# A change to a kernel

A Trainium2 kernel in Tile. Each change is traced through the code before it is run; then its result is given, and at the end why.

## The inputs

From the reference program:

~~~python
D_MODEL = 1024
BATCH = 1
SEQ = 1024
DEPTH = 1
DEC_BATCH = 8
DEC_SEQ = 1
PAST_LEN = 2048
PAGE_SIZE = 128
MIX_WIDTH = 2 * D_MODEL
SSD_WIDTH = MIX_WIDTH // 2
SSD_HEAD_DIM = 64
SSD_HEADS = SSD_WIDTH // SSD_HEAD_DIM
SSD_GROUPS = 4
SSD_HEADS_PER_GROUP = SSD_HEADS // SSD_GROUPS
SSD_STATE = 128
SSD_CHUNK = 128
CONV_W = 4
CONV_DIM = SSD_WIDTH + 2 * SSD_GROUPS * SSD_STATE
ATT_WIDTH = MIX_WIDTH // 4
ATT_HEAD_DIM = 64
ATT_HEADS = ATT_WIDTH // ATT_HEAD_DIM
DILATED_PAIRS = ((128, 1), (512, 4), (2048, 16))
MAX_WINDOW = 2048
ATT_BLOCK = 128
ROPE_THETA = 500000.0
ROPE_DIM = ATT_HEAD_DIM // 4
MEM_LEN = 256
CROSS_WIDTH = MIX_WIDTH // 4
CROSS_HEADS = 4
CROSS_HEAD_DIM = CROSS_WIDTH // CROSS_HEADS
NORM_EPS = 1e-6
N_IN = 2 * SSD_WIDTH + 2 * SSD_GROUPS * SSD_STATE + SSD_HEADS + 4 * ATT_WIDTH + 2 * CROSS_WIDTH
kernel_name = 'hymba_ssd_dilated_swa_memxattn_step'
F32 = jnp.float32
~~~

The reference program's inputs, by name, type and shape:

~~~text
x_prompt: float32 [1, 1024, 1024]
x_sample: float32 [8, 1, 1024]
mem_prompt: float32 [1, 256, 1024]
cache_win_k: float32 [1, 8, 2048, 8, 64]
cache_win_v: float32 [1, 8, 2048, 8, 64]
cache_mem_k: float32 [1, 8, 256, 4, 128]
cache_mem_v: float32 [1, 8, 256, 4, 128]
state_conv: float32 [1, 8, 3, 2048]
state_ssm: float32 [1, 8, 16, 64, 128]
pos_sample: int32 [8, 1]
ln_g: float32 [1, 1024]
w_in: float32 [1, 1024, 6160]
conv_w: float32 [1, 4, 2048]
conv_b: float32 [1, 2048]
dt_bias: float32 [1, 16]
a_log: float32 [1, 16]
d_skip: float32 [1, 16]
ssd_norm_g: float32 [1, 1024]
mem_norm_g: float32 [1, 1024]
w_mem_kv: float32 [1, 1024, 1024]
w_out: float32 [1, 2048, 1024]
final_norm_g: float32 [1024]
~~~

## The kernel

This version passes the check below. Parts that the changes do not touch are left out, as marked.

~~~python
import math
from collections import deque
from contextlib import ExitStack
import numpy as np
import concourse.bass as bass
import concourse.tile as tile
from concourse import mybir
from concourse._compat import with_exitstack
F32 = mybir.dt.float32
F32R = mybir.dt.float32r
I32 = mybir.dt.int32
AF = mybir.ActivationFunctionType
ALU = mybir.AluOpType
AX = mybir.AxisListType
PSUM = bass.MemoryType.PSUM
DRAM = bass.MemoryType.DRAM
P = 128
D = 1024
S = 1024
NB = 8
NT = S // P
KT = D // P
TOK = S + NB
CH = TOK // 3
EPS = 1e-6
BIG = 1.0e30
HUGE = 3.0e38
C_Z, C_X, C_B, C_C, C_DT = 0, 1024, 2048, 2560, 3072
C_Q, C_K, C_V, C_GA, C_QC, C_GC = 3088, 3600, 4112, 4624, 5136, 5648
@with_exitstack
def hybrid_step(ctx: ExitStack, tc: tile.TileContext, i, o, dbg=None):
    nc = tc.nc
    PE, ACT, DVE, POOL, SP = nc.tensor, nc.scalar, nc.vector, nc.gpsimd, nc.sync
    const = ctx.enter_context(tc.tile_pool(name="const", bufs=1))
    dram = ctx.enter_context(tc.tile_pool(name="dram", bufs=1, space=DRAM))
    phase = {}
    def psum_phase(name, **bufs):
        if phase:
            phase["guard"].__exit__(None, None, None)
        phase["guard"] = tc.tile_pool(name="psum" + name, bufs=1, space=PSUM, reuse_waits="tile")
        phase["pool"], phase["bufs"] = phase["guard"].__enter__(), bufs
    def bank(tag, name):
        return phase["pool"].tile([P, 512], F32, tag=tag, name=name, bufs=phase["bufs"][tag])
    psum_phase("A", acc=4, tp=2, o=2)
    def load(name, shape, dt=F32, src=None, pool=const):
        t = pool.tile(shape, dt, tag=name, name=name)
        SP.dma_start(t, i[name] if src is None else src)
        return t
    def as32(ap):
        return ap.bitcast(F32)
    def split(h, l, src, hi=ACT, lo=POOL, mid=None):
        if hi is ACT:
            ACT.copy(h, src)
        else:
            hi.tensor_copy(h, src)
        lo.tensor_tensor(l, src, as32(h), op=ALU.subtract)
    ident = load("ident", [P, P])
    identr = const.tile([P, P], F32R, tag="identr", name="identr")
    ACT.copy(identr, ident)
    nhalf = const.tile([P, 1], F32, tag="nhalf", name="nhalf")
    POOL.memset(nhalf, -0.5)
    def rstd(out, ss, n, scale, eps):
        POOL.tensor_scalar(out, ss, scale, eps, op0=ALU.mult, op1=ALU.add)
        POOL.tensor_tensor(out, out, nhalf[:n], op=ALU.pow)
    guards = {}
    def open_pool(name, side="left"):
        guards[name] = tc.tile_pool(name=name, bufs=1, side=side, reuse_waits="tile")
        return guards[name].__enter__()
    def close_pool(*names):
        for name in names:
            guards.pop(name).__exit__(None, None, None)
# ... lines 72 to 74 left out
    def add(name, prepare, work):
        fill.append([name, prepare, work, None])
    def spend(ns):
        now[0] += ns
        for b in list(background):
            if now[0] >= b[0]:
                wait = next(b[1], None)
                if wait is None:
                    background.remove(b)
                else:
                    b[0] = now[0] + wait
# ... lines 86 to 99 left out
    def until(name):
        while name not in finished:
            if not step():
                assert name in finished, name
    def drain():
        while step():
            pass
    def drive(main, ratio):
        owed = 0.0
        for ns in main:
            owed += -ns if ns < 0 else ns * ratio
            if ns > 0:
                spend(ns)
            while owed > 0:
                ns = step()
                if not ns:
                    owed = 0.0
                owed -= ns
    def later(ns, work):
        background.append([now[0] + ns, work])
    def settle():
        while background:
            b = min(background)
            now[0] = max(now[0], b[0])
            spend(0)
    small = ctx.enter_context(tc.tile_pool(name="small", bufs=1))
    sm_ = lambda shape, tag: small.tile(shape, F32, tag=tag, name=tag)
# ... lines 127 to 129 left out
    cat_d = dram.tile([2, NT, P, 8, P], F32, tag="cat_d", name="cat_d")
    z_d = dram.tile([8, P, S], F32, tag="z_d", name="z_d")
    hp_ = open_pool("hpool", "right")
    hTh = hp_.tile([P, KT, TOK], F32R, tag="hTh", name="hTh")
    hTl = hp_.tile([P, KT, TOK], F32R, tag="hTl", name="hTl")
# ... lines 135 to 139 left out
    def wpiece(name, src, n, dst=None):
        raw = wp_.tile([P, 2, 512], F32, tag="raw", name="raw_" + name, bufs=3)
        for ap, off in src:
            SP.dma_start(raw[:, :, off:off + ap.shape[1]], ap.rearrange("(k p) n -> p k n", p=P))
        h = wp_.tile([P, 2, 512], F32R, tag="wh", name="wh_" + name, bufs=6)
        l = wp_.tile([P, 2, 512], F32R, tag="wl", name="wl_" + name, bufs=6)
        split(h[:, :, :n], l[:, :, :n], raw[:, :, :n], lo=DVE)
        return h, l
    def wslot(name, cols, w=None):
        w = i["w_in"] if w is None else w
        out = []
        for j in range(4):
            off, src = 0, []
            for c0, n in cols:
                src.append((w[256 * j:256 * j + 256, c0:c0 + n], off))
                off += n
            out.append(wpiece(f"{name}{j}", src, off))
        return out
    def tok_major(ps, slot, xh, xl, n=512):
        for kt in range(KT):
            wh, wl = (t[:, kt % 2, :n] for t in slot[kt // 2])
            a, b = xh(kt), xl(kt)
            PE.matmul(ps, lhsT=a, rhs=wh, start=(kt == 0), stop=False)
            PE.matmul(ps, lhsT=a, rhs=wl, start=False, stop=False)
            PE.matmul(ps, lhsT=b, rhs=wh, start=False, stop=(kt == KT - 1))
    def fslot(name, c0, n=P, w=None):
        raw = w2_.tile([P, KT, P], F32, tag="fraw", name="raw_" + name, bufs=2)[:, :, :n]
        SP.dma_start(raw, (i["w_in"] if w is None else w)[:, c0:c0 + n].rearrange("(k p) n -> p k n", p=P))
        h = w2_.tile([P, KT, P], F32R, tag="fwh", name="wh_" + name, bufs=2)[:, :, :n]
        l = w2_.tile([P, KT, P], F32R, tag="fwl", name="wl_" + name, bufs=2)[:, :, :n]
        split(h, l, raw)
        return h, l
    q_d = dram.tile([S, 512], F32, tag="q_d", name="q_d")
    def gain(name, pool):
        t = pool.tile([P, D], F32, tag="gain", name=name)
        SP.dma_start(t, i[name].unsqueeze(0).to_broadcast([P, D]))
        return t
    def norm_T(pool, name, src, n, g, dh, dl):
        x = pool.tile([P, D], F32, tag="x", name="x_" + name, bufs=2)[:n]
        SP.dma_start(x, src)
        xs = pool.tile([P, D], F32, tag="xs", name="xs_" + name, bufs=2)[:n]
        ss = pool.tile([P, 1], F32, tag="ss", name="ss_" + name, bufs=2)[:n]
        ACT.activation(xs, x, AF.Square, accum_out=ss)
        rs = pool.tile([P, 1], F32, tag="rs", name="rs_" + name, bufs=2)[:n]
# ... lines 184 to 193 left out
    def rope(out, x, n, c, s, eng):
        t = xp_.tile([P, 4, 8, 8], F32, tag="ropet", name="ropet", bufs=2)[:n]
        cb, sb = (v.unsqueeze(1).to_broadcast([n, 8, 8]) for v in (c, s))
        x1, x2 = x[:, :, 0:8], x[:, :, 8:16]
        eng.tensor_tensor(t[:, 0], x1, cb, op=ALU.mult)
        eng.tensor_tensor(t[:, 1], x2, sb, op=ALU.mult)
        eng.tensor_tensor(t[:, 2], x2, cb, op=ALU.mult)
        eng.tensor_tensor(t[:, 3], x1, sb, op=ALU.mult)
        eng.tensor_tensor(out[:, :, 0:8], t[:, 0], t[:, 1], op=ALU.subtract)
        eng.tensor_tensor(out[:, :, 8:16], t[:, 2], t[:, 3], op=ALU.add)
    pos = load("pos_sample", [NB, 1], I32, pool=xc_)
    inv = load("inv", [NB, 8], src=i["inv"].unsqueeze(0).to_broadcast([NB, 8]), pool=xc_)
    posf = xc_.tile([NB, 1], F32, tag="posf", name="posf")
    DVE.tensor_copy(posf, pos)
    ang = xc_.tile([NB, 8], F32, tag="ang", name="ang")
    DVE.tensor_scalar(ang, inv, posf, None, op0=ALU.mult)
    turn = xc_.tile([NB, 8], F32, tag="turn", name="turn")
    turni = xc_.tile([NB, 8], I32, tag="turni", name="turni")
# ... lines 212 to 214 left out
    red = xc_.tile([NB, 8], F32, tag="red", name="red")
# ... lines 216 to 220 left out
    for sign in (1.0, -1.0):
        over = xc_.tile([NB, 8], F32, tag=f"over{sign}", name="over")
# ... lines 223 to 225 left out
    sin_s = xc_.tile([NB, 8], F32, tag="sin_s", name="sin_s")
    cos_s = xc_.tile([NB, 8], F32, tag="cos_s", name="cos_s")
    halfpi = xc_.tile([NB, 1], F32, tag="halfpi", name="halfpi")
    POOL.memset(halfpi, math.pi / 2)
    ACT.activation(sin_s, red, AF.Sin)
    neg = xc_.tile([NB, 8], F32, tag="neg", name="neg")
# ... lines 232 to 234 left out
    def norm_chunk(T):
        cs = slice(T * P, T * P + P) if T < NT else slice(S, TOK)
        src = i["x_prompt"][cs] if T < NT else i["x_sample"]
        norm_T(xp_, f"{T}", src, cs.stop - cs.start, ln_g, hTh[:, :, cs], hTl[:, :, cs])
    norm_chunk(0)
    qs_d = dram.tile([NB, 512], F32, tag="qs_d", name="qs_d")
    for name, c0, out, row in (("q", C_Q, q_d, qs_d), ("k", C_K, o["win_k"], o["win_k_s"]), ("v", C_V, o["win_v"], o["win_v_s"])):
        slot = wslot(name, [(c0, 512)])
        for T in range(NT + 1):
            if name == "q" and T < NT:
                norm_chunk(T + 1)
            n = P if T < NT else NB
            cs = slice(T * P, T * P + n)
            ps = bank("acc", f"{name}{T}")[:n]
            tok_major(ps, slot, lambda kt: hTh[:, kt, cs], lambda kt: hTl[:, kt, cs])
            t = xp_.tile([P, 512], F32, tag="qkv", name=f"{name}sb{T}", bufs=2)[:n]
            DVE.tensor_copy(t, ps)
            if name != "v":
                c, s = (cos[:, T], sin[:, T]) if T < NT else (cos_s, sin_s)
                v = t.rearrange("p (h d) -> p h d", h=8)
                rope(v, v, n, c, s, POOL)
            SP.dma_start(out[cs] if T < NT else row, t)
    def memory_kv():
        mth = xp_.tile([P, KT, 256], F32R, tag="mth", name="mth")
        mtl = xp_.tile([P, KT, 256], F32R, tag="mtl", name="mtl")
        mem_g = gain("mem_norm_g", xp_)
        for m in range(2):
            ms = slice(m * P, (m + 1) * P)
            norm_T(xp_, f"m{m}", i["mem_prompt"][ms], P, mem_g, mth[:, :, ms], mtl[:, :, ms])
        for f in range(8):
            wh, wl = fslot(f"m{f}", P * f, w=i["w_mem_kv"])
            ps = bank("acc", f"mem{f}")[:, :256]
            for kt in range(KT):
                PE.matmul(ps, lhsT=wh[:, kt], rhs=mth[:, kt], start=(kt == 0), stop=False)
                PE.matmul(ps, lhsT=wl[:, kt], rhs=mth[:, kt], start=False, stop=False)
                PE.matmul(ps, lhsT=wh[:, kt], rhs=mtl[:, kt], start=False, stop=(kt == KT - 1))
            t = xp_.tile([P, 256], F32, tag="mkv", name=f"mkv{f}", bufs=2)
            DVE.tensor_copy(t, ps)
            SP.dma_start(o["mem_k" if f < 4 else "mem_v"][:, f % 4], t)
    memory_kv()
    close_pool("xpool", "xcpool", "wpool")
    def feature_tile(name, c0, done, m=P):
        def work(wh, wl):
            for c in range(3):
                ps = bank("acc", f"{name}_{c}")[:m, :CH]
                cs = slice(c * CH, (c + 1) * CH)
                for kt in range(KT):
                    PE.matmul(ps, lhsT=wh[:, kt], rhs=hTh[:, kt, cs], start=(kt == 0), stop=False)
                    PE.matmul(ps, lhsT=wl[:, kt], rhs=hTh[:, kt, cs], start=False, stop=False)
                    PE.matmul(ps, lhsT=wh[:, kt], rhs=hTl[:, kt, cs], start=False, stop=(kt == KT - 1))
                    if kt == KT - 1:
                        done(ps, c, cs)
                    yield 437.0
        add(name, lambda: fslot(name, c0, m), lambda slot: work(*slot))
    def gate(acc_of, kt, gs, name):
        def done(ps, c, cs):
            t = gp_.tile([P, CH], F32, tag="gt", name=f"gt_{name}{c}", bufs=2)
            g = gp_.tile([P, CH], F32, tag="gg", name=f"gg_{name}{c}", bufs=2)
            ACT.activation(t, ps, AF.Tanh, scale=0.5)
            DVE.scalar_tensor_tensor(g, t, 1.0, ps, op0=ALU.add, op1=ALU.mult)
            n = min(cs.stop, S) - cs.start
            acc = acc_of()
            v = acc[:, cs.start:cs.start + n]
            DVE.scalar_tensor_tensor(v, v, 0.5, g[:, :n], op0=ALU.mult, op1=ALU.mult)
            if n < CH:
                POOL.tensor_scalar(gs, g[:, n:], 0.5, None, op0=ALU.mult)
                SP.dma_start(cat_d[0, :, :, kt].rearrange("t p n -> p t n"), acc.rearrange("p (t n) -> p t n", n=P))
        return done
    def z_tile(f):
        zs_ = []
        def done(ps, c, cs):
            if c == 0:
                zs_.append(gp_.tile([P, S], F32, tag="z", name=f"z{f}"))
            z = zs_[0]
            t = gp_.tile([P, CH], F32, tag="gt", name=f"tz{f}{c}", bufs=2)
            ACT.activation(t, ps, AF.Tanh, scale=0.5)
            n = min(cs.stop, S) - cs.start
            DVE.scalar_tensor_tensor(z[:, cs.start:cs.start + n], t[:, :n], 1.0, ps[:, :n], op0=ALU.add, op1=ALU.mult)
            if n < CH:
                DVE.scalar_tensor_tensor(zs[:, f], t[:, n:], 1.0, ps[:, n:], op0=ALU.add, op1=ALU.mult)
                SP.dma_start(z_d[f], z)
        feature_tile(f"z{f}", C_Z + P * f, done)
    def sample_attention(b_, name, H, sets, q_rows, rows_k, rows_v, scale, new, out):
        hd, R = 512 // H, NB * H
        t_ = lambda shape, tag, bufs=1: b_.tile(shape, F32, tag=tag, name=tag + name, bufs=bufs)
        sc = t_([P, sets, NB, H], "sc")
        for b in range(NB):
            qb = t_([P, 512], "qb")
            SP.dma_start(qb, q_rows[b:b + 1].to_broadcast([P, 512]))
            for s_ in range(sets):
                kt, pr = t_([P, 512], "kt", 3), t_([P, 512], "pr", 2)
                SP.dma_start(kt, rows_k(b, s_))
                POOL.tensor_tensor(pr, kt, qb, op=ALU.mult)
                DVE.tensor_reduce(sc[:, s_, b], pr.rearrange("p (h d) -> p h d", h=H), axis=AX.X, op=ALU.add)
        yield 1300.0 * sets * NB + 4000
        W = sets * P + (NB if new else 0)
        st = t_([R, W], "st")
        for s_ in range(sets):
            tp = bank("tp", f"sT{name}{s_}")
            PE.transpose(tp[:R, :P], sc[:, s_].rearrange("p b h -> p (b h)"), ident)
            DVE.tensor_copy(st[:, s_ * P:(s_ + 1) * P], tp[:R, :P])
        if new:
# ... lines 337 to 362 left out
        tp = bank("tp", f"sP{name}")
# ... lines 364 to 371 left out
        om = [t_([P, 512], "pr", 2) for _ in range(2)]
        order = [(g, s_, c) for g in range(2) for s_ in range(sets) for c in range(4)]
        tiles = {}
        def load_v(n):
            if n < len(order):
                g, s_, c = order[n]
                tiles[n] = t_([P, 512], "kt", 3)
                SP.dma_start(tiles[n], rows_v(4 * g + c, s_))
        for n in range(3):
            load_v(n)
        yield 3000.0
        for n, (g, s_, c) in enumerate(order):
            b, rr = 4 * g + c, slice(32 * c, 32 * c + H)
            if s_ == 0 and c == 0:
                POOL.memset(om[g], 0.0)
                ob = bank("o", f"so{name}{g}")
            PE.matmul(ob[rr], lhsT=pt[:, s_, b * H:(b + 1) * H], rhs=tiles.pop(n), start=(s_ == 0),
                      stop=(s_ == sets - 1 and not new), skip_group_check=True)
            load_v(n + 3)
            if s_ == sets - 1:
                if new:
                    PE.matmul(ob[rr], lhsT=pt[:NB, sets, b * H:(b + 1) * H], rhs=vn, start=False, stop=True, skip_group_check=True)
                DVE.tensor_tensor(om[g][rr], ob[rr], hm[rr], op=ALU.mult)
            yield 1200.0
        yield 2000.0
        fo = bank("tp", f"sfo{name}")
        for g in range(2):
            for f in range(4):
                PE.matmul(fo[:, (f * 2 + g) * 4:(f * 2 + g) * 4 + 4], lhsT=om[g][:, f * P:(f + 1) * P], rhs=sb4, start=True, stop=True, skip_group_check=True)
        DVE.tensor_copy(out, fo[:, :32].rearrange("p (f b) -> p f b", b=NB))
    psum_phase("B", acc=2, sc=2, tp=2, o=2)
    wk, wv, ck, cv = (i["cache_" + n] for n in ("win_k", "win_v", "mem_k", "mem_v"))
    dil = (1, 4, 16)
    win = lambda a: lambda b, s_: a[b, 2048 - 128 * dil[s_]:2048:dil[s_]]
    ca_ = [open_pool("cacc"), open_pool("cacc01")]
    sa_ = open_pool("saw")
    later(0, sample_attention(sa_, "w", 8, 3, qs_d, win(wk), win(wv), 0.125, (o["win_k_s"], o["win_v_s"], 3.0), oAs))
    cp_ = open_pool("cpool")
    CS = 128 ** -0.5
    mkh = cp_.tile([P, 4, 256], F32R, tag="mkh", name="mkh")
    mkl = cp_.tile([P, 4, 256], F32R, tag="mkl", name="mkl")
    mvs = cp_.tile([P, 2, 4, P], F32, tag="mvs", name="mvs")
    q_c, cacc = {}, {}
    def q_tile(c):
        def done(ps, n, cs):
            if n == 0:
                q_c[c] = [cp_.tile([P, S], F32R, tag=t, name=f"{t}{c}", bufs=2) for t in ("qch", "qcl")]
            qh, ql = q_c[c]
            e = min(cs.stop, S) - cs.start
            split(qh[:, cs.start:cs.start + e], ql[:, cs.start:cs.start + e], ps[:, :e], lo=DVE)
            if e < CH:
                DVE.tensor_copy(qcs[:, c], ps[:, e:])
        feature_tile(f"qc{c}", C_QC + P * c, done)
    def cross_attention():
        units = [(c, b, t) for c in range(4) for b in range(2) for t in range(2)]
        ps, pts, N = {}, {}, len(units)
        for n in range(N + 3):
            if n < N:
                c, b, t = units[n]
                until(f"qc{c}")
                qh, ql = q_c[c]
                sc = bank("sc", f"csc{n}")
                mx = cp_.tile([P, 3, 2], F32, tag="cmx", name=f"cmx{n}", bufs=4)
                p = ps[n] = cp_.tile([P, 2, 256], F32, tag="cp", name=f"cp{n}", bufs=4)
                for k in range(2):
                    T = 4 * b + 2 * t + k
                    v, cs = sc[:, 256 * k:256 * k + 256], slice(T * P, (T + 1) * P)
                    PE.matmul(v, lhsT=qh[:, cs], rhs=mkh[:, c], start=True, stop=False)
                    PE.matmul(v, lhsT=ql[:, cs], rhs=mkh[:, c], start=False, stop=False)
                    PE.matmul(v, lhsT=qh[:, cs], rhs=mkl[:, c], start=False, stop=True)
                DVE.tensor_reduce(mx[:, 0], sc.rearrange("p (k n) -> p k n", k=2), axis=AX.X, op=ALU.max)
                DVE.tensor_scalar(mx[:, 1], mx[:, 0], -CS, None, op0=ALU.mult)
                for k in range(2):
                    ACT.activation(p[:, k], sc[:, 256 * k:256 * k + 256], AF.Exp, scale=CS, bias=mx[:, 1, k:k + 1], accum_out=mx[:, 2, k:k + 1])
                DVE.reciprocal(mx[:, 2], mx[:, 2])
                for k in range(2):
                    DVE.tensor_scalar(p[:, k], p[:, k], mx[:, 2, k:k + 1], None, op0=ALU.mult)
                yield 640.0
            if 2 <= n < N + 2:
                c, b, t = units[n - 2]
                if t == 0:
                    pts[c, b] = cp_.tile([P, 2, 512], F32, tag="cpt", name=f"cpt{c}{b}", bufs=2)
                tp = bank("tp", f"cpT{n}").rearrange("p (m q) -> p m q", m=2)
                p = ps.pop(n - 2)
                for k in range(2):
                    for m in range(2):
                        PE.transpose(tp[:, m, k * P:(k + 1) * P], p[:, k, m * P:(m + 1) * P], ident)
                ACT.copy(pts[c, b][:, :, 256 * t:256 * t + 256], tp)
                yield 436.0
            if n >= 3 and units[n - 3][2] == 1:
# ... lines 462 to 466 left out
                if b == 0:
                    cacc[c] = ca_[c < 2].tile([P, S], F32, tag="cacc", name=f"cacc{c}", bufs=2)
                ACT.copy(cacc[c][:, 512 * b:512 * b + 512], ob)
                if b == 1:
                    finished.add(f"cross{c}")
                yield 1716.0
    def sample_cross(b_):
        qc_d = dram.tile([NB, 512], F32, tag="qc_d", name="qc_d")
        tp = bank("tp", "qcT")
        for c in range(4):
            PE.transpose(tp[:NB, c * P:(c + 1) * P], qcs[:, c], ident)
        qcr = b_.tile([NB, 512], F32, tag="qcr", name="qcr")
        DVE.tensor_copy(qcr, tp[:NB])
        SP.dma_start(qc_d, qcr)
        mem = lambda a: lambda b, s_: a[b, s_ * P:(s_ + 1) * P]
        yield from sample_attention(b_, "m", 4, 2, qc_d, mem(ck), mem(cv), CS, None, oXs)
    for c in range(4):
        q_tile(c)
    sam_ = open_pool("sam")
    for f in range(8):
        t = cp_.tile([P, 256], F32, tag="mkr", name=f"mkr{f}", bufs=2)
        SP.dma_start(t, o["mem_k" if f < 4 else "mem_v"][:, f % 4])
        if f < 4:
            split(mkh[:, f], mkl[:, f], t)
        else:
            if f == 4:
                until("qc0")
            tp = bank("tp", f"mvT{f}")
            for m in range(2):
                PE.transpose(tp[:, m * P:(m + 1) * P], t[:, m * P:(m + 1) * P], ident)
            ACT.copy(mvs[:, :, f - 4], tp[:, :256].rearrange("p (m d) -> p m d", m=2))
    gates = lambda c: feature_tile(f"gc{c}", C_GC + P * c, gate(lambda: cacc[c], 4 + c, gsX[:, c], f"x{c}"))
    for c in range(2):
        gates(c)
    def b1_main():
        started = False
        for ns in cross_attention():
            yield ns
            if not started and "qc3" in finished:
                started = True
                later(0, sample_cross(sam_))
    drive(b1_main(), 1.3)
    drain()
    settle()
    close_pool("sam", "cpool", "saw", "cacc01")
    psum_phase("B2", acc=2, sc=3, tp=2, o=1)
    ap_ = open_pool("apool")
    mask1, mask3 = load("mask1", [P, 256], pool=ap_), load("mask3", [P, P], pool=ap_)
    ml_d = dram.tile([4, 96, P], F32, tag="ml_d", name="ml_d")
    w_d = dram.tile([4, 3, 2, S], F32, tag="w_d", name="w_d")
    aacc = {}
    def window_attention(hp):
        hs = slice(hp * P, (hp + 1) * P)
        big = lambda tag, dt=F32, bufs=1: ap_.tile([P, S], dt, tag=tag, name=f"{tag}_{hp}", bufs=bufs)
        q2, kk = [big(f"q2{h}", F32R) for h in range(2)], [big(f"kk{h}", F32R) for h in range(2)]
        kl = big("kl", F32R)
        win_k, win_v = o["win_k"][:, hs], o["win_v"][:, hs]
        for c in range(2):
            rows = slice(512 * c, 512 * c + 512)
            qt = ap_.tile([P, 4, 2, 64], F32, tag="qt", name=f"qt_{hp}{c}")
            kt = ap_.tile([P, 4, 2, 64], F32, tag="kt", name=f"kt_{hp}{c}")
            SP.dma_start(qt, q_d[rows, hs].rearrange("(c p) (h d) -> p c h d", p=P, h=2))
            SP.dma_start(kt, win_k[rows].rearrange("(c p) (h d) -> p c h d", p=P, h=2))
            qs4 = ap_.tile([P, 4, 4, 64], F32R, tag="qs4", name=f"qs4_{hp}{c}")
            ks4 = ap_.tile([P, 4, 2, 2, 64], F32R, tag="ks4", name=f"ks4_{hp}{c}")
            kls = ap_.tile([P, 4, 2, 64], F32R, tag="kls", name=f"kls_{hp}{c}")
            ACT.copy(qs4[:, :, 0:4:3], qt)
            DVE.tensor_tensor(qs4[:, :, 1:3], qt, as32(qs4[:, :, 0:4:3]), op=ALU.subtract)
            ACT.copy(ks4.rearrange("p c h t d -> p (c h) t d"),
                     kt.rearrange("p c h d -> p (c h) d").unsqueeze(2).to_broadcast([P, 8, 2, 64]))
            POOL.tensor_tensor(kls, kt, as32(ks4[:, :, :, 0]), op=ALU.subtract)
            yield -3000.0
            qv, kv, lv = (t.rearrange(s) for t, s in ((qs4, "p c b d -> p c (b d)"), (ks4, "p c h t d -> p c h (t d)"), (kls, "p c h d -> p c (h d)")))
            for dst, src in ((q2[0], lambda b: qv[:, b, 0:P]), (kk[0], lambda b: kv[:, b, 0]), (kl, lambda b: lv[:, b]),
                             (q2[1], lambda b: qv[:, b, P:2 * P]), (kk[1], lambda b: kv[:, b, 1])):
                tp = bank("tp", f"qkT_{hp}{c}")
                for b in range(4):
                    PE.transpose(tp[:, b * P:(b + 1) * P].bitcast(F32R), src(b), identr)
                ACT.copy(dst[:, rows], tp)
                yield 250.0
        v1, v2, v3 = (ap_.tile([P, 8, P], F32, tag=f"v{n}", name=f"v{n}_{hp}") for n in range(3))
        SP.dma_start(v1, win_v.rearrange("(b p) d -> p b d", p=P))
        for b in range(2):
            SP.dma_start(v2[:, 4 * b:4 * b + 4], win_v[512 * b:512 * b + 512].rearrange("(p r) d -> p r d", r=4))
        SP.dma_start(v3, win_v.rearrange("(p r) d -> p r d", r=8))
        ml = ap_.tile([P, 2, 2, 3, 8], F32, tag="ml", name=f"ml_{hp}")
        acc = [big("acc1", bufs=2), big("acc2"), big("acc3")]
        aacc[hp] = acc[0]
        units = []
        for T in range(8):
            units.append((0, T, slice(128 * T, 128 * T + 128), slice(128 * max(T - 1, 0), 128 * T + 128),
                          [(v1, t) for t in range(max(T - 1, 0), T + 1)]))
        for b in range(2):
            for r in range(4):
                units.append((1, r * 2 + b, slice(512 * b + r, 512 * b + 512, 4), slice(r, 512 * b + 512, 4),
                              [(v2, 4 * t + r) for t in range(b + 1)]))
        for r in range(8):
            units.append((2, r, slice(r, S, 8), slice(r, S, 8), [(v3, r)]))
        halves = [slice(64 * h, 64 * h + 64) for h in range(2)]
        ps, pts, ob, N = {}, {}, None, len(units)
        for n in range(N + 4):
            if n < N:
                pair, u, qsl, ksl, vts = units[n]
                w = len(vts) * P
                sc = bank("sc", f"sc_{hp}{n}").rearrange("p (h k) -> p h k", h=2)
                mask = mask3 if pair == 2 else mask1[:, 256 - w:]
                for h in range(2):
                    PE.matmul(sc[:, h, :w], lhsT=q2[h][:, qsl], rhs=kk[h][:, ksl], start=True, stop=False)
                    PE.matmul(sc[:, h, :w], lhsT=q2[h][halves[h], qsl], rhs=kl[halves[h], ksl], start=False, stop=True)
                    sm = ap_.tile([P, 256], F32, tag="sm", name=f"sm_{hp}{n}{h}", bufs=6)[:, :w]
                    mx, den = ml[:, 0, h, pair, u:u + 1], ml[:, 1, h, pair, u:u + 1]
                    DVE.tensor_tensor_reduce(out=sm, in0=sc[:, h, :w], in1=mask, scale=-0.125, scalar=HUGE,
                                             op0=ALU.add, op1=ALU.min, accum_out=mx)
                    p = ps[n, h] = ap_.tile([P, 256], F32, tag="p", name=f"p_{hp}{n}{h}", bufs=6)
                    ACT.activation(p[:, :w], sm, AF.Exp, scale=-1.0, bias=mx, accum_out=den)
                yield 430.0
            if 2 <= n < N + 2:
                k = len(units[n - 2][4])
                tp = bank("tp", f"pT_{hp}{n}").rearrange("p (h k) -> p h k", h=2)
                pt = pts[n - 2] = ap_.tile([P, 2, 256], F32, tag="pt", name=f"pt_{hp}{n}", bufs=3)
                for h in range(2):
                    p = ps.pop((n - 2, h))
                    for t in range(k):
                        PE.transpose(tp[:, h, t * P:(t + 1) * P], p[:, t * P:(t + 1) * P], ident)
                DVE.tensor_copy(pt[:, :, :k * P], tp[:, :, :k * P])
                yield 218.0 * k
            if n >= 4:
# ... lines 594 to 597 left out
                for t, (v, b) in enumerate(vts):
                    for h in range(2):
                        PE.matmul(ob[halves[h], m % 4], lhsT=v[:, b, halves[h]], rhs=pt[:, h, t * P:(t + 1) * P],
                                  start=(t == 0), stop=(t == len(vts) - 1), skip_group_check=True)
                if m % 4 == 3:
                    g = m // 4 % 2
                    if pair == 0:
                        dst = acc[0][:, 512 * g:512 * g + 512].rearrange("p (b q) -> p b q", b=4)
                    elif pair == 1:
                        dst = acc[1][:, 512 * g:512 * g + 512].rearrange("p (q r) -> p r q", r=4)
                    else:
                        dst = acc[2].rearrange("p (q r) -> p r q", r=8)[:, 4 * g:4 * g + 4]
                    ACT.copy(dst, ob)
                yield 268.0 * len(vts)
        tp = bank("tp", f"mlT_{hp}")
        PE.transpose(tp[:96, :P], ml.rearrange("p a h r u -> p (a h r u)"), ident)
        mlT = ap_.tile([96, P], F32, tag="mlT", name=f"mlT_{hp}", bufs=1)
        DVE.tensor_copy(mlT, tp[:96, :P])
        SP.dma_start(ml_d[hp], mlT)
        rb = ap_.tile([16, 2, 3, P], F32, tag="rb", name=f"rb_{hp}", bufs=1)
        for a in range(2):
            src = ml_d[hp, a * 48:(a + 1) * 48].rearrange("(h r u) n -> r h (u n)", h=2, r=3)
            SP.dma_start(rb[:, a, 0], src[0].rearrange("h (t n) -> h t n", t=8))
            for h in range(2):
                SP.dma_start(rb[8 * h:8 * h + 8, a, 1], src[1, h].rearrange("(r t m) -> t r m", r=4, t=8))
                SP.dma_start(rb[8 * h:8 * h + 8, a, 2], src[2, h].rearrange("(r t m) -> t r m", r=8, t=8))
        nat = ap_.tile([16, 2, 3, P], F32, tag="nat", name=f"nat_{hp}", bufs=1)
        POOL.tensor_copy(nat[:, :, 0], rb[:, :, 0])
# ... lines 626 to 628 left out
        mm = ap_.tile([16, P], F32, tag="mm", name=f"mm_{hp}", bufs=1)
        wt = ap_.tile([16, 3, P], F32, tag="wt", name=f"wt_{hp}", bufs=1)
        DVE.tensor_tensor(mm, nat[:, 0, 0], nat[:, 0, 1], op=ALU.min)
        DVE.tensor_tensor(mm, mm, nat[:, 0, 2], op=ALU.min)
        bc = lambda t: t.unsqueeze(1).to_broadcast([16, 3, P])
        DVE.tensor_tensor(wt, bc(mm), nat[:, 0], op=ALU.subtract)
        ACT.activation(wt, wt, AF.Exp)
        DVE.tensor_tensor(nat[:, 1], wt, nat[:, 1], op=ALU.mult)
        DVE.tensor_tensor(mm, nat[:, 1, 0], nat[:, 1, 1], op=ALU.add)
        DVE.tensor_tensor(mm, mm, nat[:, 1, 2], op=ALU.add)
        DVE.reciprocal(mm, mm)
        DVE.tensor_tensor(wt, wt, bc(mm), op=ALU.mult)
        SP.dma_start(w_d[hp].rearrange("r h (t n) -> (h t) r n", t=8), wt)
        for r in range(3):
            wb = ap_.tile([P, S], F32, tag="wb", name=f"wb_{hp}{r}")
            SP.dma_start(wb, w_d[hp, r].unsqueeze(1).to_broadcast([2, 64, S]))
            (DVE if r == 0 else POOL).tensor_tensor(acc[r], acc[r], wb, op=ALU.mult)
        DVE.tensor_tensor(acc[0], acc[0], acc[1], op=ALU.add)
        DVE.tensor_tensor(acc[0], acc[0], acc[2], op=ALU.add)
        finished.add(f"att{hp}")
    for c in range(2, 4):
        gates(c)
    order = (("z0", "z1"), ("z2", "ga0", "z3"), ("z4", "ga1", "z5"), ("z6", "ga2", "z7"))
    for hp in range(4):
        for name in order[hp]:
            n = int(name[-1])
            if name[0] == "z":
                z_tile(n)
            else:
                feature_tile(name, C_GA + P * n, gate(lambda n=n: aacc[n], n, gsA[:, n], f"a{n}"))
        drive(window_attention(hp), 1.4)
    feature_tile("ga3", C_GA + P * 3, gate(lambda: aacc[3], 3, gsA[:, 3], "a3"))
    drain()
    DVE.tensor_tensor(catAXs[:, :4], oAs, gsA, op=ALU.mult)
    DVE.tensor_tensor(catAXs[:, 4:], oXs, gsX, op=ALU.mult)
    close_pool("apool", "cacc", "gp")
    psum_phase("C", acc=2, sc=2, tp=2, o=2)
    cs2_ = ctx.enter_context(tc.tile_pool(name="catS2", bufs=1, reuse_waits="tile"))
    c2_ = lambda shape, tag: cs2_.tile(shape, F32, tag=tag, name=tag)
    xsr, dts, nega, dsk = c2_([P, 16, NB], "xsr"), c2_([NB, 16], "dts"), c2_([P, 16], "nega"), c2_([P, 8], "dsk")
    ng = load("ssd_norm_g", [P, 8], pool=cs2_)
    cw, cb = load("conv_w", [P, 16, 4], pool=cs2_), load("conv_b", [P, 16], pool=cs2_)
    tri = load("tri", [P, P], pool=cs2_)
    ones = c2_([P, P], "ones")
    sc_ = open_pool("scpool")
    dp_ = open_pool("dpool")
    one = lambda shape, tag, dt=F32: sc_.tile(shape, dt, tag=tag, name=tag)
    tmp = lambda shape, tag, dt=F32: dp_.tile(shape, dt, tag=tag, name=tag)
    for h in range(2):
        SP.dma_start(dsk[64 * h:64 * h + 64], i["d_skip"].rearrange("(t h) -> h t", h=2)[h].unsqueeze(0).to_broadcast([64, 8]))
    POOL.tensor_scalar(cw, cw, 0.5, None, op0=ALU.mult)
    POOL.tensor_scalar(cb, cb, 0.5, None, op0=ALU.mult)
    POOL.memset(ones, 1.0)
    sel = load("sel", [32, 16], pool=dp_)
    selr = one([32, 16], "selr", F32R)
    ACT.copy(selr, sel)
    dtb = tmp([P, 16], "dtb")
    SP.dma_start(dtb, i["dt_bias"].unsqueeze(0).to_broadcast([P, 16]))
# ... lines 687 to 689 left out
    dtT = tmp([16, TOK], "dtT")
    feature_tile("dt", C_DT, lambda ps, c, cs: DVE.tensor_copy(dtT[:, cs], ps), 16)
    drain()
    u = tmp([P, 9, 16], "dtu")
    tp = bank("tp", "dtt")
    for T in range(9):
        n = P if T < 8 else NB
        PE.transpose(tp[:n, 16 * T:16 * T + 16], dtT[:, T * P:T * P + n], ident[:16, :16])
    POOL.memset(u[:, 8], 0.0)
# ... lines 699 to 717 left out
    DVE.tensor_tensor(adt, dt[:, :8], nega.unsqueeze(1).to_broadcast([P, 8, 16]), op=ALU.mult)
    flat = lambda t: t.rearrange("p t h -> p (t h)")
    cs_p, tot_p = bank("sc", "cs_p"), bank("sc", "tot_p")
    PE.matmul(cs_p[:, :P], lhsT=tri, rhs=flat(adt), start=True, stop=True)
    PE.matmul(tot_p[:, :P], lhsT=ones, rhs=flat(adt), start=True, stop=True)
    acs = one([P, 8, 16], "acs")
    dtd = one([P, 8, 16], "dtd")
# ... lines 725 to 731 left out
    split(ac2[:, :, 0], ac2[:, :, 1], acs)
    rows = one([32, S], "rows", F32R)
    for b in range(2):
        tp = bank("tp", f"rows{b}")
        for T in range(4):
            PE.transpose(tp[:32, T * P:(T + 1) * P].bitcast(F32R), ac2[:, 4 * b + T].rearrange("p a h -> p (a h)"), identr)
        DVE.tensor_copy(rows[:, 512 * b:512 * b + 512], tp[:32])
    close_pool("dpool")
    sp_ = open_pool("spool")
    cvp = one([P, 16, 3], "cvp")
    ss_d = dram.tile([4, S], F32, tag="ss_d", name="ss_d")
    rs_d = dram.tile([4, S], F32, tag="rs_d", name="rs_d")
    def conv_tile(ft, pool, key):
        state = []
        def done(ps, c, cs):
            if c == 0:
                state.append(cv_.tile([P, 3 + TOK], F32, tag="xb", name=f"xb{ft}", bufs=2))
                POOL.memset(state[0][:, 0:3], 0.0)
            xb = state[0]
            ACT.copy(xb[:, 3 + cs.start:3 + cs.stop], ps)
            if c < 2:
                return
            POOL.tensor_copy(cvp[:, ft], xb[:, S:S + 3])
            POOL.tensor_copy(xsr[:, ft], xb[:, 3 + S:])
            xc = xconv[key] = pool.tile([P, S], F32, tag=key[0], name=f"xc{ft}")
# ... lines 757 to 759 left out
            for b in range(2):
                half = slice(512 * b, 512 * b + 512)
                t = cv_.tile([P, 512], F32, tag="tanh", name=f"th{ft}{b}")
                ACT.activation(t, xc[:, half], AF.Tanh)
# ... lines 764 to 766 left out
    def conv_group(g):
        pool = (cv_, cvB_)[g % 2]
        for key, ft in (("xB", 8 + g), ("x0", 2 * g), ("xC", 12 + g), ("x1", 2 * g + 1)):
            conv_tile(ft, pool, (key, g))
    def ssd_group(g):
# ... lines 772 to 774 left out
        for f in (2 * g, 2 * g + 1):
            zt[f] = sp_.tile([P, S], F32, tag="zt", name=f"zt{f}", bufs=3)
            SP.dma_start(zt[f], z_d[f])
        hs = slice(4 * g, 4 * g + 4)
        bc64 = lambda t, n=4: t.unsqueeze(2).to_broadcast([P, n, 64])
        cols = lambda T: slice(T * P, (T + 1) * P)
        halves = [slice(512 * b, 512 * b + 512) for b in range(2)]
        xds, xes, bts, sts, cbms, ms, cxs, st = {}, {}, {}, {}, {}, {}, {}, None
        for k in range(12):
            if k < 8:
# ... lines 785 to 789 left out
                xds[T] = sp_.tile([P, 4, 64], F32, tag="xdt", name=f"xdt{g}{T}", bufs=8)
                DVE.tensor_tensor(xds[T], x4, bc64(dt[:, T, hs]), op=ALU.mult)
                xes[T] = sp_.tile([P, 4, 64], F32, tag="xdd", name=f"xdd{g}{T}", bufs=2)
                DVE.tensor_tensor(xes[T], x4, bc64(dtd[:, T, hs]), op=ALU.mult)
                bts[T] = sp_.tile([P, P], F32, tag="bt", name=f"bt{g}{T}", bufs=2)
                ACT.copy(bts[T], tp[:, 256:384])
                yield 327.0
            if k in (1, 5):
                b = k // 4
                cbp = bank("sc", f"cb{g}{b}")
                for T in range(4):
                    c = cols(4 * b + T)
                    PE.matmul(cbp[:, cols(T)], lhsT=Bt[:, c], rhs=Ct[:, c], start=True, stop=True)
                cbms[b] = sp_.tile([P, 4, P], F32, tag="cbm", name=f"cbm{g}{b}", bufs=2)
                DVE.tensor_tensor(cbms[b], cbp.rearrange("p (t l) -> p t l", t=4), tri.unsqueeze(1).to_broadcast([P, 4, P]), op=ALU.mult)
                yield 872.0
            if 2 <= k < 10:
                u = k - 2
                b, h = u // 4, u % 4
                ab = bank("sc", f"ab{g}{u}")
                PE.matmul(ab, lhsT=selr[:, 4 * g + h:4 * g + h + 1].to_broadcast([32, P]), rhs=rows[:, halves[b]], start=True, stop=True)
                m = ms[u] = sp_.tile([P, 4, P], F32, tag="m", name=f"m{g}{u}", bufs=3)
                for T in range(4):
# ... lines 813 to 815 left out
                cx = cxs[u] = sp_.tile([P, 512], F32, tag="cx", name=f"cx{g}{u}", bufs=3)
                ACT.activation(cx, ab, AF.Exp)
                POOL.tensor_tensor(cx, cx, Ct[:, halves[b]], op=ALU.mult)
                yield 213.0
            if 1 <= k < 9:
                T = k - 1
                sts[T] = st
                sn = bank("tp", f"sn{g}{T}")[:, :256]
                PE.matmul(sn, lhsT=bts.pop(T), rhs=xes.pop(T).rearrange("p h d -> p (h d)"), start=True, stop=True)
                new = sp_.tile([P, 4, 64], F32, tag="st", name=f"st{g}{T}", bufs=8)
                sn4 = sn.rearrange("p (h d) -> p h d", h=4)
                if st is None:
                    DVE.tensor_copy(new, sn4)
                else:
                    stc = sp_.tile([P, 4, 64], F32, tag="stc", name=f"stc{g}{T}")
# ... lines 831 to 834 left out
            if k >= 4:
# ... lines 836 to 838 left out
                if j == 0:
                    yb = bank("o", f"y{g}{u}")
                m, cx, o_ = ms.pop(u), cxs.pop(u), slice(64 * j, 64 * j + 64)
                for n in range(4):
                    T = 4 * b + n
                    off = sts[T] is not None
                    PE.matmul(yb[o_, cols(n)], lhsT=xds[T][:, h], rhs=m[:, n], start=True, stop=not off, skip_group_check=True)
                    if off:
                        PE.matmul(yb[o_, cols(n)], lhsT=sts[T][:, h], rhs=cx[:, cols(n)], start=False, stop=True, skip_group_check=True)
                if j == 1:
                    f = 2 * g + jp
                    yt = sp_.tile([P, 512], F32, tag="yt", name=f"yt{g}{u}")
                    DVE.scalar_tensor_tensor(yt, xt[jp][:, halves[b]], dsk[:, f:f + 1], yb, op0=ALU.mult, op1=ALU.add)
                    POOL.tensor_tensor(zt[f][:, halves[b]], zt[f][:, halves[b]], yt, op=ALU.mult)
                yield 1000.0
        tp = bank("tp", f"fin{g}")
        for k in range(2):
            PE.transpose(tp[:, cols(k)], st[:, 2 * k:2 * k + 2].rearrange("p h d -> p (h d)"), ident)
        so = sp_.tile([P, 256], F32, tag="so", name=f"so{g}", bufs=1)
        ACT.copy(so, tp[:, :256])
        SP.dma_start(o["ssm"][256 * g:256 * g + 256].rearrange("(k p) n -> p k n", p=P), so.rearrange("p (k n) -> p k n", k=2))
        sqs = {}
        for b in range(2):
            for f in range(2):
                sqs[b, f] = sp_.tile([P, 512], F32, tag="sq", name=f"sq{g}{b}{f}", bufs=4)
# ... lines 864 to 866 left out
        for b in range(2):
            for f in range(2):
                for k in range(2):
                    r = 64 * b + 32 * k
                    PE.matmul(nb[r:r + 1, :256], lhsT=ones[:, 0:1], rhs=sqs[b, f][:, 256 * k:256 * k + 256], start=(f == 0), stop=(f == 1), skip_group_check=True)
        yield 1000.0
        sr = sp_.tile([P, 256], F32, tag="sr", name=f"sr{g}", bufs=1)
        for r in range(0, P, 32):
            ACT.copy(sr[r:r + 1], nb[r:r + 1, :256])
        SP.dma_start(ss_d[g].rearrange("(a n) -> a n", a=4), sr[0:P:32])
        rs = sp_.tile([P, 8], F32, tag="rs", name=f"rs{g}", bufs=1)
        SP.dma_start(rs, ss_d[g].rearrange("(p n) -> p n", n=8))
        POOL.tensor_scalar(rs, rs, 1.0 / 256, 4 * EPS, op0=ALU.mult, op1=ALU.add)
        POOL.tensor_tensor(rs, rs, nhalf.to_broadcast([P, 8]), op=ALU.pow)
        SP.dma_start(rs_d[g].rearrange("(p n) -> p n", n=8), rs)
        for b in range(2):
            half = slice(512 * b, 512 * b + 512)
            rb = sp_.tile([P, 512], F32, tag="rsb", name=f"rsb{g}{b}", bufs=1)
            SP.dma_start(rb, rs_d[g, half].unsqueeze(0).to_broadcast([P, 512]))
# ... lines 886 to 893 left out
    for g in range(3):
        conv_group(g + 1)
        drive(ssd_group(g), 1.9)
        drain()
    SP.dma_start(o["conv"], cvp)
# ... lines 899 to 902 left out
    yo = [op1.tile([P, D], F32, tag=f"yo{T}", name=f"yo{T}") for T in range(N1)]
    pieces = {}
    def out_piece(stage, half, q):
        r0 = 1024 * (1 - stage) + 256 * q
        raw = ow.tile([P, 2, 512], F32, tag="oraw", name=f"oraw{stage}{half}{q}", bufs=2)
        SP.dma_start(raw, i["w_out"][r0:r0 + 256, 512 * half:512 * half + 512].rearrange("(k p) n -> p k n", p=P))
        wh = ow.tile([P, 2, 512], F32R, tag="owh", name=f"owh{stage}{half}{q}", bufs=8)
        wl = ow.tile([P, 2, 512], F32R, tag="owl", name=f"owl{stage}{half}{q}", bufs=8)
        split(wh, wl, raw)
        pieces[half, q] = wh, wl
    def out_chunk(stage, T, fin=None):
        n = P if T < NT else NB
        cs = slice(T * P, T * P + n)
        def prepare():
            xh = ow.tile([P, 8, P], F32R, tag="oxh", name=f"oxh{stage}{T}", bufs=2)[:, :, :n]
            xl = ow.tile([P, 8, P], F32R, tag="oxl", name=f"oxl{stage}{T}", bufs=2)[:, :, :n]
            if stage == 0:
                SP.dma_start(yo[T][:n], i["x_prompt"][cs] if T < NT else i["x_sample"])
            if T < NT:
                ct = ow.tile([P, 8, P], F32, tag="oct", name=f"oct{stage}{T}", bufs=2)
                SP.dma_start(ct, cat_d[stage, T])
            else:
                ct = catSs if stage else catAXs
            split(xh, xl, ct, lo=DVE)
            return xh, xl
        def work(xh, xl):
            y = yo[T][:n]
            for half in range(2):
                ps = bank("acc", f"op{stage}{T}{half}")[:n]
                for kt in range(8):
                    wh, wl = (t[:, kt % 2] for t in pieces[half, kt // 2])
                    PE.matmul(ps, lhsT=xh[:, kt], rhs=wh, start=(kt == 0), stop=False)
                    PE.matmul(ps, lhsT=xh[:, kt], rhs=wl, start=False, stop=False)
                    PE.matmul(ps, lhsT=xl[:, kt], rhs=wh, start=False, stop=(kt == 7))
                    if kt == 7:
                        hs = slice(512 * half, 512 * half + 512)
                        DVE.tensor_tensor(y[:, hs], y[:, hs], ps, op=ALU.add)
                    yield 640.0
            if stage == 1:
                ss = fin.tile([P, 2], F32, tag="oss", name=f"oss{T}", bufs=2)[:n]
                for half in range(2):
                    sq = fin.tile([P, 512], F32, tag="osq", name=f"osq{T}{half}", bufs=2)[:n]
# ... lines 945 to 947 left out
                DVE.scalar_tensor_tensor(y, y, ss[:, 0:1], fg[:n], op0=ALU.mult, op1=ALU.mult)
                SP.dma_start(o["y"][cs] if T < NT else o["y_s"], y)
        add(f"out{stage}{T}", prepare, lambda x: work(*x))
    for half in range(2):
        for q in range(4):
            out_piece(0, half, q)
    for T in range(N1):
        out_chunk(0, T)
    drive(ssd_group(3), 1.9)
    close_pool("convB", "spool", "scpool")
    def sample_ssm(b_):
        t_ = lambda shape, tag, bufs=1: b_.tile(shape, F32, tag=tag, name=tag, bufs=bufs)
# ... lines 960 to 964 left out
        u, t = t_([P, 16, NB], "svu"), t_([P, 16, NB], "svt")
        bc = lambda ap: ap.to_broadcast([P, 16, NB])
        DVE.tensor_tensor(u, xsr, bc(cw[:, :, 3:4]), op=ALU.mult)
        DVE.tensor_tensor(u, u, bc(cb.unsqueeze(2)), op=ALU.add)
# ... lines 969 to 973 left out
        xs_d = dram.tile([NB, 2048], F32, tag="xs_d", name="xs_d")
        dt_d = dram.tile([NB, 16], F32, tag="dt_d", name="dt_d")
        y_d = dram.tile([NB, 1024], F32, tag="y_d", name="y_d")
# ... lines 977 to 1017 left out
        tp = bank("tp", "ysT")
# ... lines 1019 to 1031 left out
        POOL.tensor_tensor(rs, rs, nhalf.unsqueeze(2).to_broadcast([P, 4, NB]), op=ALU.pow)
# ... lines 1033 to 1037 left out
    yo += [op2.tile([P, D], F32, tag=f"yo{T}", name=f"yo{T}") for T in range(N1, NT + 1)]
# ... lines 1039 to 1055 left out
IN_SHAPES = ["x_prompt", "x_sample", "mem_prompt", "cache_win_k", "cache_win_v", "cache_mem_k", "cache_mem_v",
             "state_conv", "state_ssm", "pos_sample", "ln_g", "w_in", "conv_w", "conv_b", "dt_bias", "a_log",
             "d_skip", "ssd_norm_g", "mem_norm_g", "w_mem_kv", "w_out", "final_norm_g"]
OUTS = {
# ... lines 1060 to 1063 left out
def feature_tiles(a):
    a = a.reshape(a.shape[:-1] + (a.shape[-1] // P, P))
    return np.ascontiguousarray(np.moveaxis(a, (-1, -2), (0, 1)))
def arrays_in(inp):
# ... lines 1068 to 1094 left out
    out["sel"] = np.tile(np.eye(16, dtype=np.float32), (2, 1))
    return {n: np.ascontiguousarray(v) for n, v in out.items()}
def kernel(**inputs):
# ... lines 1098 to 1101 left out
    i = {n: nc.dram_tensor(n, a.shape, mybir.dt.from_np(a.dtype), kind="ExternalInput").ap() for n, a in arrays.items()}
    o = {n: nc.dram_tensor("o_" + n, s, F32, kind="ExternalOutput").ap() for n, s in OUTS.items()}
# ... lines 1104 to 1119 left out
~~~

## The check

Each version is built for the chip and then run in the instruction-level simulator with its race detector on. The run must end, and the outputs must be finite and agree with the reference within bounds. A version can fail by a data race, a semaphore race, a deadlock, NaN or inf, wrong values, a read of memory that it has not written, or a refusal by the build. The simulator fills memory that was never written with NaN and refuses most reads of bytes that still belong to an earlier tile. Tile gives a tile its slot at its first write; tiles of one tag take their slots in the order in which the code first writes them, while other ready work may be reordered; a deadlock over slots is found when the kernel is built.

## Change 1, to the kernel above

~~~diff
--- before.py
+++ after.py
@@ -515,11 +515,14 @@
     ml_d = dram.tile([4, 96, P], F32, tag="ml_d", name="ml_d")
     w_d = dram.tile([4, 3, 2, S], F32, tag="w_d", name="w_d")
     aacc = {}
+    kl, halves = [], [slice(64 * h, 64 * h + 64) for h in range(2)]
+    for h in range(2):
+        kl.append(ap_.tile([P, S], F32R, tag=f"kl{h}", name=f"kl{h}"))
+        POOL.memset(kl[h][halves[1 - h]], 0.0)
     def window_attention(hp):
         hs = slice(hp * P, (hp + 1) * P)
         big = lambda tag, dt=F32, bufs=1: ap_.tile([P, S], dt, tag=tag, name=f"{tag}_{hp}", bufs=bufs)
         q2, kk = [big(f"q2{h}", F32R) for h in range(2)], [big(f"kk{h}", F32R) for h in range(2)]
-        kl = big("kl", F32R)
         win_k, win_v = o["win_k"][:, hs], o["win_v"][:, hs]
         for c in range(2):
             rows = slice(512 * c, 512 * c + 512)
@@ -537,12 +540,16 @@
             POOL.tensor_tensor(kls, kt, as32(ks4[:, :, :, 0]), op=ALU.subtract)
             yield -3000.0
             qv, kv, lv = (t.rearrange(s) for t, s in ((qs4, "p c b d -> p c (b d)"), (ks4, "p c h t d -> p c h (t d)"), (kls, "p c h d -> p c (h d)")))
-            for dst, src in ((q2[0], lambda b: qv[:, b, 0:P]), (kk[0], lambda b: kv[:, b, 0]), (kl, lambda b: lv[:, b]),
+            for dst, src in ((q2[0], lambda b: qv[:, b, 0:P]), (kk[0], lambda b: kv[:, b, 0]), (None, lambda b: lv[:, b]),
                              (q2[1], lambda b: qv[:, b, P:2 * P]), (kk[1], lambda b: kv[:, b, 1])):
                 tp = bank("tp", f"qkT_{hp}{c}")
                 for b in range(4):
                     PE.transpose(tp[:, b * P:(b + 1) * P].bitcast(F32R), src(b), identr)
-                ACT.copy(dst[:, rows], tp)
+                if dst is None:
+                    for h in range(2):
+                        ACT.copy(kl[h][halves[h], rows], tp[halves[h]])
+                else:
+                    ACT.copy(dst[:, rows], tp)
                 yield 250.0
         v1, v2, v3 = (ap_.tile([P, 8, P], F32, tag=f"v{n}", name=f"v{n}_{hp}") for n in range(3))
         SP.dma_start(v1, win_v.rearrange("(b p) d -> p b d", p=P))
@@ -562,7 +569,6 @@
                               [(v2, 4 * t + r) for t in range(b + 1)]))
         for r in range(8):
             units.append((2, r, slice(r, S, 8), slice(r, S, 8), [(v3, r)]))
-        halves = [slice(64 * h, 64 * h + 64) for h in range(2)]
         ps, pts, ob, N = {}, {}, None, len(units)
         for n in range(N + 4):
             if n < N:
@@ -572,7 +578,8 @@
                 mask = mask3 if pair == 2 else mask1[:, 256 - w:]
                 for h in range(2):
                     PE.matmul(sc[:, h, :w], lhsT=q2[h][:, qsl], rhs=kk[h][:, ksl], start=True, stop=False)
-                    PE.matmul(sc[:, h, :w], lhsT=q2[h][halves[h], qsl], rhs=kl[halves[h], ksl], start=False, stop=True)
+                    PE.matmul(sc[:, h, :w], lhsT=q2[h][:, qsl], rhs=kl[h][:, ksl], start=False, stop=True)
+                for h in range(2):
                     sm = ap_.tile([P, 256], F32, tag="sm", name=f"sm_{hp}{n}{h}", bufs=6)[:, :w]
                     mx, den = ml[:, 0, h, pair, u:u + 1], ml[:, 1, h, pair, u:u + 1]
                     DVE.tensor_tensor_reduce(out=sm, in0=sc[:, h, :w], in1=mask, scale=-0.125, scalar=HUGE,
@@ -648,7 +655,7 @@
         finished.add(f"att{hp}")
     for c in range(2, 4):
         gates(c)
-    order = (("z0", "z1"), ("z2", "ga0", "z3"), ("z4", "ga1", "z5"), ("z6", "ga2", "z7"))
+    order = (("z0",), ("z1", "z2", "ga0"), ("z3", "z4", "ga1"), ("z5", "z6", "ga2", "z7"))
     for hp in range(4):
         for name in order[hp]:
             n = int(name[-1])
@@ -656,7 +663,7 @@
                 z_tile(n)
             else:
                 feature_tile(name, C_GA + P * n, gate(lambda n=n: aacc[n], n, gsA[:, n], f"a{n}"))
-        drive(window_attention(hp), 1.4)
+        drive(window_attention(hp), 1.1)
     feature_tile("ga3", C_GA + P * 3, gate(lambda: aacc[3], 3, gsA[:, 3], "a3"))
     drain()
     DVE.tensor_tensor(catAXs[:, :4], oAs, gsA, op=ALU.mult)
~~~

### Trace

1. Hunks in diff order.
 - `kl, halves = [], [...]` moves to the enclosing scope. Two F32R tiles `[P, S]`, tags `kl0` and `kl1`, come from `ap_`, and POOL memsets half of each to zero.
 - `kl = big("kl", F32R)` is removed.
 - The transpose loop: the `kl` destination becomes `None`, and two 64-partition ACT copies from `tp` replace one.
 - The local `halves` is removed.
 - The score matmul with `kl` goes from 64 to 128 contraction rows, and the `h` loop is split in two.
 - `order` regroups the fill tiles.
 - The drive ratio goes from 1.4 to 1.1.

2. Names. `window_attention` used `halves` and `kl` as locals and now reads them from the closure. The printed body no longer assigns either, so no unbound local arises there; lines 594 to 597 are left out. `ssd_group` binds its own `halves`. Tags `kl0`/`kl1` do not meet `kls` or `kk0`. Both lists are filled before the first `drive(window_attention(hp), 1.1)`.

3. Who writes all of `kl[h]` before the matmul reads it? For h=0 the memset covers `halves[1]`, partitions 64-127, all 1024 columns. `ACT.copy(kl[h][halves[h], rows], tp[halves[h]])` covers 0-63 in columns 0-511 (c=0) and 512-1023 (c=1). For h=1 the halves swap. Both c trips precede the units loop, so all 128 x 1024 words are written. For hp=1..3 the zero half is never overwritten, since every copy goes to `halves[h]`. No NaN is left in the tile.

4. Is the arithmetic unchanged? `qs4[:, :, 0:4:3]` puts the high parts at slots 0 (head 0) and 3 (head 1); `qs4[:, :, 1:3]` puts the low parts at 1 and 2. `qv[:, b, 0:P]` transposed gives `q2[0]`: high head 0 on 0-63, low head 0 on 64-127. `q2[1]` has low head 1 on 0-63 and high head 1 on 64-127. `lv` transposed has head 0 on 0-63 and head 1 on 64-127. The new product therefore gives high q times low k on `halves[h]`, plus finite low q times 0. This is the old sum; values hold.

5. PSUM groups. Unit n owns one `sc` bank: h=0 in columns 0 to w-1, h=1 from 256. The order is start h0, add h0, start h1, add h1. The Trainium skill's PSUM page says `first_mm` clears the written bits, not the data, of the whole bank. When h1 starts, h0's group has had its second matmul, and matmuls start and complete in program order on TensorE. h0's sums stay. The split also puts DVE's reads after both heads' matmuls in code order. All four matmuls now use rows 0-127, so the former row-tile mix between head 1's 64-row matmul and its full-height neighbour is gone. The `tp` bank is read by two ACT copies, on the one engine and after the transposes; Tile sees both as accessors.

6. Ordering of `kl` over hp. ACT's copy for hp=1 overwrites what hp=0's matmuls read. This is a write-after-read on one live tile; Tile tracks access history and adds the wait. The old single-slot tag carried the same need through release. The memset and the ACT copies touch disjoint partitions, so no order between them is needed. The memset half and the copy half are both read by the same matmul, which depends on POOL and on ACT.

7. Bytes from closed pools. `kl0` gets its slot at the memset, on bytes of tiles of a closed pool; the accessors of those tiles were all emitted before `close_pool`, following `drain()` and `settle()`. Could ACT's first copy into the other half escape the reuse wait? `conv_tile` has a comparable form: POOL memsets `state[0][:, 0:3]`, then ACT fills other columns of the tile. The pool is opened with `reuse_waits="tile"`; nothing printed makes the wait cover only the memset half.

8. Space: one more `[P, S]` tile, +4096 B per partition. `apool` afterwards:
 - masks 1536; q2, kk, kl0, kl1 6x4096 = 24576
 - qt, kt, qs4, ks4, kls 14336; v tiles 12288; ml 384
 - acc1 x2, acc2, acc3 16384; sm, p, pt 6144 each = 18432
 - mlT 512, rb 3072, nat 3072, mm 512, wt 1536, wb 4096.

 Sum: 100736. Others: hTh and hTl 2 x 33024 = 66048; fraw, fwh, fwl 24576; z, gt, gg 4096+2752+2752 = 9600; cacc 8192. Total: 209152. About 208 KiB leaves about 3,700 for `const` and `small`. `ident` and `identr` take 1024, and `nhalf` a few bytes. The sample tiles (`zs`, `oAs`, `gsA`, `qcs`, `catAXs` and so on) have 32 or 64 words each, about 1.5 KiB together. Their declarations are partly left out, so the total is not closed, but the visible parts fit with about 1 KiB over.

9. Is `POOL.memset` legal on F32R? POOL already writes F32R through `POOL.tensor_tensor(kls, ...)`, and the memset gives the F32R matmul operand a producer of its own dtype. Every earlier memset in print goes to F32. The Trainium skill does not say that a memset refuses this dtype. Start partitions 0 and 64 with 64 rows are ordinary. This remains a risk of build refusal that the code does not settle.

10. Fill queue and the two `acc1` slots. hp=2's `acc1` needs hp=0's slot, whose last user is `ga0`. A feature tile costs 24 x 437 = 10488. The main generator per hp yields 2500 + 10320 + 218x35 + 268x35 = 29830; times 1.1 plus 6000 gives 38813.
 - hp=0: gc2, gc3, z0 = 31464, finished.
 - hp=1: z1, z2, ga0 = 31464, finished before hp=2 is emitted. `aacc[0]` was set in hp=0.
 - hp=2: z3, z4, ga1 = 31464, finished before hp=3 needs hp=1's slot.
 - hp=3: z5, z6, ga2, z7 = 41952, so part of z7 is left to `drain()` with ga3.

 `step` is partly left out, but the margins are about 7 us. With the smaller ratio every `ga` still precedes the reuse of its slot, so no slot cycle forms.

11. Coverage: z0 to z7 appear once each, ga0 to ga2 once, ga3 after the loop. The `z_d` writes and the gates' `cat_d[0]` writes stay complete before phase C. `gates(2)` and `gates(3)` read `cacc` before `close_pool("apool", "cacc", "gp")`.

12. Weighing. Values, initialisation, bank groups, reuse order and the fill order all close. The riskiest new access is the full-height read of `kl[h]`, closed by `POOL.memset(kl[h][halves[1 - h]], 0.0)` together with the ACT copies into `halves[h]`. What remains open is a build refusal, by the memset dtype or by the narrow SBUF margin; neither is shown. The forecast is a pass.

Verdict before the run: it passes the check (chance of passing: 75 in 100).

### Result

The version was refused by the build.

~~~text
AssertionError: memset: ap has dtype dt.float32r, which MEMSET cannot write (the compiler back end fails NEFF generation with NCC_IXCG864, an ISA check); memset a float32 bitcast of the access pattern instead, ap.bitcast(dt.float32), which fills it with the constant's float32 bits (a float32r matmul truncates the low 12 mantissa bits of whatever the tile holds)
  line 1112, in kernel: hybrid_step(tc, i, o)
  line 521, in hybrid_step: POOL.memset(kl[h][halves[1 - h]], 0.0)
~~~

## Trying a fix

Step 9 of the trace named this line as a risk of refusal by dtype and left it open. The message settles it: `POOL.memset(kl[h][halves[1 - h]], 0.0)`, line 521, hands MEMSET an access pattern of dt.float32r. The repair has to supply the same zero bytes through a float32 view; `as32` is already there.

~~~diff
--- before.py
+++ after.py
@@ -519,5 +519,5 @@
     for h in range(2):
         kl.append(ap_.tile([P, S], F32R, tag=f"kl{h}", name=f"kl{h}"))
-        POOL.memset(kl[h][halves[1 - h]], 0.0)
+        POOL.memset(as32(kl[h][halves[1 - h]]), 0.0)
     def window_attention(hp):
         hs = slice(hp * P, (hp + 1) * P)
~~~

The view covers the same partitions and columns as float32, and a float32 zero has all bits clear, so the matmul reads exact zeros. No other printed memset writes an F32R tile. The refusal came before the pools of the later phases were laid out, so the narrow SBUF margin is untested, as is any check that an F32R matmul operand was written as F32R. Both could still show, but a pass is more likely. Chance of passing: 77 in 100.

The patched version passed the check.

The run confirms that the float32 view is accepted, that no second fault stood behind the refusal, and that the narrow SBUF margin and the operand's dtype brought no refusal; the patched version was not run on a chip. The patch cures the fault: the memset clears the same bytes, through a dtype it can write. It adds no order and gives up no part of the change. No other printed memset needs it.

## Why change 1 failed

The rule comes from the build message: a memset's operand may not have the matmul dtype `F32R`, and a tile of that dtype is cleared through a float32 view. A slice such as `kl[h][halves[1 - h]]` keeps its tile's dtype. Before the change `kl` needed no memset: `ACT.copy` wrote all its rows, and the matmuls read 64 of them per head.

On a chip. The build refuses this version, so no program exists and nothing reaches a chip.

The trace in hindsight. Step 9 stopped at the right line and let it go. It took `POOL.tensor_tensor(kls, ...)` as evidence that POOL may memset F32R, but that shows only what another instruction may write. Its remark that the memset gives the matmul operand "a producer of its own dtype" is no test of whether a memset accepts that dtype.

Step 9 noted that the earlier memsets in print go to F32, but gave this too little weight. The later ones (`ones`, `u[:, 8]`, `state[0][:, 0:3]`) do too, while printed F32R tiles are filled by `ACT.copy`, `tensor_tensor` and the like. Step 12 then treated the open question as a small remainder.

The byte total of step 8 and the times of step 10 recount correctly. The space margin that steps 8 and 12 left open is the same in the patched version, which built.

To carry over. When a change adds a memset on a tile declared `F32R`, check the dtype of the operand against what MEMSET itself may write; another instruction writing F32R on the same engine does not settle it.
